# A change to a kernel

A Trainium2 kernel in raw Bass. Each change is traced through the code before it is run; then its result is given, and at the end why.

## The inputs

From the reference program:

~~~python
D_MODEL = 1024
BATCH = 1
SEQ = 256
DEPTH = 2
DN_ALPHA = (2.0 * DEPTH) ** 0.25
DN_BETA = (8.0 * DEPTH) ** -0.25
LN_EPS = 1e-5
RWKV_WIDTH = D_MODEL // 2
RWKV_HEAD = 64
RWKV_HEADS = RWKV_WIDTH // RWKV_HEAD
RWKV_W_RANK = 64
RWKV_A_RANK = 64
RWKV_G_RANK = 128
RWKV_GN_EPS = 1e-5 * RWKV_HEAD
RWKV_COLS = 3 * RWKV_WIDTH + RWKV_W_RANK + RWKV_A_RANK + RWKV_G_RANK
MLSTM_WIDTH = D_MODEL // 2
MLSTM_HEAD = 128
MLSTM_HEADS = MLSTM_WIDTH // MLSTM_HEAD
MLSTM_CONV = 4
MLSTM_CHUNK = 64
MLSTM_COLS = 4 * MLSTM_WIDTH + 2 * MLSTM_HEADS
FOX_HEAD = 64
FOX_HEADS = D_MODEL // FOX_HEAD
FOX_WIDTH = FOX_HEADS * FOX_HEAD
FOX_QBLOCK = 128
FOX_COLS = 4 * FOX_WIDTH + FOX_HEADS
PEER_HEADS = 8
PEER_NKEYS = 128
PEER_EXPERTS = PEER_NKEYS * PEER_NKEYS
PEER_TOPK = 16
PEER_DKEY = 256
PEER_DHALF = PEER_DKEY // 2
PEER_TOKBLOCK = 128
kernel_name = 'hybrid_rwkv7_mlstm_fox_peer'
~~~

The reference program's inputs, by name, type and shape:

~~~text
x: float32 [1, 256, 1024]
l0_w_in: float32 [1024, 3848]
l0_rwkv_mu: float32 [1792]
l0_rwkv_w0: float32 [512]
l0_rwkv_w_up: float32 [64, 512]
l0_rwkv_a0: float32 [512]
l0_rwkv_a_up: float32 [64, 512]
l0_rwkv_g_up: float32 [128, 512]
l0_rwkv_k_k: float32 [512]
l0_rwkv_k_a: float32 [512]
l0_rwkv_r_k: float32 [8, 64]
l0_rwkv_ln_g: float32 [8, 64]
l0_rwkv_ln_b: float32 [8, 64]
l0_mlstm_conv_w: float32 [4, 1024]
l0_mlstm_conv_b: float32 [1024]
l0_mlstm_ig_b: float32 [4]
l0_mlstm_fg_b: float32 [4]
l0_mlstm_hn_g: float32 [4, 128]
l0_mlstm_hn_b: float32 [4, 128]
l0_w_out: float32 [1024, 1024]
l0_ln1_g: float32 [1024]
l0_ln1_b: float32 [1024]
l0_peer_wq: float32 [1024, 2048]
l0_peer_k1: float32 [8, 128, 128]
l0_peer_k2: float32 [8, 128, 128]
l0_peer_u: float32 [16384, 1024]
l0_peer_v: float32 [16384, 1024]
l0_ln2_g: float32 [1024]
l0_ln2_b: float32 [1024]
l1_w_in: float32 [1024, 4112]
l1_fox_qn_g: float32 [16, 64]
l1_fox_kn_g: float32 [16, 64]
l1_fox_f_b: float32 [16]
l1_w_out: float32 [1024, 1024]
l1_ln1_g: float32 [1024]
l1_ln1_b: float32 [1024]
l1_peer_wq: float32 [1024, 2048]
l1_peer_k1: float32 [8, 128, 128]
l1_peer_k2: float32 [8, 128, 128]
l1_peer_u: float32 [16384, 1024]
l1_peer_v: float32 [16384, 1024]
l1_ln2_g: float32 [1024]
l1_ln2_b: float32 [1024]
~~~

## The kernel

This version passes the check below. Parts that the changes do not touch are left out, as marked.

~~~python
from contextlib import ExitStack
import concourse.bass as bass
from concourse import mybir
F32 = mybir.dt.float32
U32 = mybir.dt.uint32
ALU = mybir.AluOpType
ACT = mybir.ActivationFunctionType
AX_X = mybir.AxisListType.X
P = 128
D = 1024
SEQ = 256
NB = SEQ // P
# ... lines 13 to 18 left out
CH = 64
NCH = SEQ // CH
RWKV_COLS = 3 * RW + 64 + 64 + 128
MW = 512
MH, MN = 4, 128
LEVELS = [2, 4, 8, 16, 32]
# ... lines 25 to 28 left out
SLOTS = EH * TOPK
GROUPS = 4
FIRST_GROUPS = ((0, 1), (1, 2), (2, 4), (4, 6), (6, 8))
RING = 8
UNROLL = 16
DIAGS = 4
HALF_RING = RING // 2
# ... lines 36 to 42 stand in the diff
WRING = 3
BIG = 3.0e38
def unit_heads():
    return [(b, 2 * q + odd) for b in range(NB) for odd in range(2) for q in range(RH // 2)]
UNITS = unit_heads()
UNIT = {bh: u for u, bh in enumerate(UNITS)}
def parameter_rows():
    rows, at = {}, 0
    for name, n in (("mu", RWKV_COLS // P), ("w0", RT), ("a0", RT), ("k_k", RT), ("k_a", RT), ("r_k", RT),
                    ("ln_g", RT), ("ln_b", RT), ("conv_w", 4 * 8), ("conv_b", 8), ("hn_g", MH), ("hn_b", MH),
                    ("qn_g", 8), ("kn_g", 8)):
        rows[name] = (at, n)
        at += n
    return rows, at
def attention_plan(b):
    order = []
    for s in range(FH + 3):
        if s < FH:
            order.append(("att", FH * b + s))
        if 2 <= s < FH + 2:
            order.append(("att_turn", FH * b + s - 2))
        if s >= 3 and (s - 3) % 2:
            order.append(("att_out", (FH * b + s - 3) // 2))
    return order
NORMS = [(0, 0), (0, 1), (1, 0), (2, 0), (1, 1), (2, 1), (3, 0), (3, 1)]
# ... lines 68 to 77 stand in the diff
        if c < NB:
            plan.append(("hnum", 2))
    plan += [("y_turn", 4), ("mix_out", 4)]
    plan += [("x_turn", 4), ("peer_q", 1), ("key_turn", 4)]
    for h in range(EH):
        plan += [("peer_q", 1)] * (0 < h < EH - 1) + [("peer_s", 1)] + [("peer_q", 1)] * (h == 0)
    plan.append(("experts", 2))
    for b in range(NB):
        if b == 0:
            plan.append(("key_turn", 4))
        plan += [("x_turn", 2), ("fox_qk", 4), ("fox_v", 2), ("fox_og", 2), ("fox_f", 1), ("fox_rms", 4)]
        plan += [(name, 1) for name, _ in attention_plan(b)]
        plan += [("mix_out", 2), ("x_turn", 2)] + [("peer_q", 1), ("peer_s", 1)] * GROUPS + [("experts", 2)]
    plan += [("experts", 2)]
    return plan
def build(nc, T, out):
    ROWS, NROWS = parameter_rows()
    ctx = ExitStack()
    with ctx:
# ... lines 97 to 99 left out
        def S(name):
            if name not in sems:
                sems[name] = ctx.enter_context(nc.semaphore(name))
            return sems[name]
# ... lines 104 to 114 left out
        for name, k in order:
            if name == "experts":
                shared, at = 6, 6 + k % 2
            else:
                at = turn % shared
# ... lines 120 to 125 left out
        def claim(pe, name, k):
            if former[(name, k)]:
                before, i = former[(name, k)]
                pe.wait_ge(S(before + "_taken"), i + 1)
            return bank(name, k)
        def await_filled(eng, name, k):
            eng.wait_ge(S("banks_filled"), fills[(name, k)])
        def full(eng, name, k):
            await_filled(eng, name, k)
            return bank(name, k)
        ident = sb("ident", [P, P])
# ... lines 137 to 139 left out
        level_mask = sb("level_mask", [P, 6, P])
        level_one = sb("level_one", [P, P])
# ... lines 142 to 147 left out
        small = sb("small", [P, 4])
        cexp = sb("cexp", [P, 6])
        def par(name, i=0):
            at, n = ROWS[name]
            return pars[:, at + i:at + i + 1]
# ... lines 153 to 160 left out
        A = sb("arena", [P, ARENA])
        def cut(at, n):
            assert at + n <= ARENA, (at, n)
            return A[:, at:at + n]
        strips = []
        def add_strips(w, c0, c1, name, first, per):
            for i, c in enumerate(range(c0, c1, STRIP)):
                strips.append((T[w][:, c:min(c + STRIP, c1)].rearrange("(k p) n -> p k n", p=P),
                               min(STRIP, c1 - c), name, first + (int(i * per) if per < 1 else (i + 1) * per - 1)))
# ... lines 170 to 177 stand in the diff
        for b in range(NB):
            add_strips("l1_w_in", 0, 2 * D, "fox_qk", 4 * b, 0.5)
            add_strips("l1_w_in", 2 * D, 3 * D, "fox_v", 2 * b, 0.5)
            add_strips("l1_w_in", 3 * D, 4 * D, "fox_og", 2 * b, 0.5)
            strips_before_f.append(len(strips))
            add_strips("l1_w_in", 4 * D, 4 * D + FH, "fox_f", b, 1)
            add_strips("l1_w_out", 0, D, "mix_out", 4 + 2 * b, 0.5)
            add_strips("l1_peer_wq", 0, 2048, "peer_q", 8 + 4 * b, 0.5)
        strip_at = [0]
        def next_strip(pe):
            n = strip_at[0]
            strip_at[0] += 1
            pe.wait_ge(S(f"strip_loaded{n % WRING}"), 16 * (n // WRING + 1))
            return wring[:, n % WRING]
# ... lines 192 to 195 left out
        waup, gup = cut(3584, RW), cut(4096, RW)
        mq_all, mk_all, mv_all, mo_all = (cut(4608 + 1024 * i, 1024) for i in range(4))
        AR = cut(8704, 2048).rearrange("p (t b two n) -> p t b two n", t=RT, b=NB, two=2)
        beta_all, kappa_all, g_all, bonus_all = (cut(10752 + 1024 * i, 1024) for i in range(4))
        v_tok = cut(14848, 1024).rearrange("p (b c) -> p b c", b=NB)
        beta_tok = cut(0, 1024).rearrange("p (b c) -> p b c", b=NB)
        kappa_tok = cut(1024, 1024).rearrange("p (b c) -> p b c", b=NB)
# ... lines 203 to 209 stand in the diff
        conv_sig = lambda t: cut(33312 + 1024 * t, 1024)
        states = [cut(at, RT * RN).rearrange("p (t n) -> p t n", t=RT) for at in (35872, 30208)]
        h_tok = mq_all
        yT = cut(8704, 2048).rearrange("p (k n) -> p k n", k=KT)
        mr = sb("mrows", [P, 6, SEQ])
        pend = sb("pend", [P, RT, NCH])
        gcol = sb("gcol", [P, 4 * MH])
# ... lines 217 to 228 left out
        i16f = cut(33024, 256).rearrange("p (h two k) -> p h two k", h=EH, two=2)
# ... lines 230 to 253 left out
        RS = cut(30720, 2048).rearrange("p (t n) -> p t n", t=16)
# ... lines 255 to 261 left out
        class Steps:
            def __init__(self, eng, name):
                self.eng, self.sem, self.n = eng, S(name), 0
            def then(self, ins):
                ins.then_inc(self.sem, 1)
                self.n += 1
            def settle(self):
                self.eng.wait_ge(self.sem, self.n)
# ... lines 270 to 272 left out
        def _(sp):
            used = [0]
            def load_strips(n):
                for _ in range(n):
# ... lines 277 to 279 left out
                    if i >= WRING:
                        await_filled(sp, strips[i - WRING][2], strips[i - WRING][3])
# ... lines 282 to 286 left out
            for name, src in srcs:
                at, n = ROWS[name]
                sp.dma_start(prows[at:at + n, :], R2(src)).then_inc(S("params_loaded"), 16)
            for name, src in (("r_k", "l0_rwkv_r_k"), ("ln_g", "l0_rwkv_ln_g"), ("ln_b", "l0_rwkv_ln_b"),
                              ("qn_g", "l1_fox_qn_g"), ("kn_g", "l1_fox_kn_g")):
                at, n = ROWS[name]
                sp.dma_start(prows[at:at + n, :], T[src].rearrange("(t h) n -> t (h n)", h=2)).then_inc(S("params_loaded"), 16)
            at, n = ROWS["conv_w"]
            sp.dma_start(prows[at:at + n, :], T["l0_mlstm_conv_w"].rearrange("j (t c) -> (j t) c", c=P)).then_inc(S("params_loaded"), 16)
            at, n = ROWS["conv_b"]
            sp.dma_start(prows[at:at + n, :], R2(T["l0_mlstm_conv_b"])).then_inc(S("params_loaded"), 16)
            for name in ("hn_g", "hn_b"):
                at, n = ROWS[name]
                sp.dma_start(prows[at:at + n, :], T["l0_mlstm_" + name]).then_inc(S("params_loaded"), 16)
            sp.wait_ge(S("constants"), 1)
            for i, lo, name, n in ((0, 0, "l0_mlstm_ig_b", MH), (1, 0, "l0_mlstm_fg_b", MH), (2, 0, "l1_fox_f_b", FH),
                                   (2, 64, "l1_fox_f_b", FH)):
                sp.dma_start(small[lo:lo + n, i:i + 1], T[name].rearrange("(h o) -> h o", o=1)).then_inc(S("small_loaded"), 16)
# ... lines 305 to 335 left out
        def _(pool):
# ... lines 337 to 362 left out
            for i, m in enumerate([1] + LEVELS):
                v = level_mask[:, i, :].rearrange("p (g two m) -> p g two m", two=2, m=m)
                st.then(pool.memset(v[:, :, 0, :], 0.0))
            v = level_one[:].rearrange("p (g two) -> p g two", two=2)
            st.then(pool.memset(v[:, :, 1], 0.0))
            st.settle()
            for i in range(2):
                keep(score_mask[:, i, CH:P], [[0, CH]], -CH, 1)
            for i, m in enumerate([1] + LEVELS):
                v = level_mask[:, i, :].rearrange("p (g two m) -> p g two m", two=2, m=m)[:, :, 1, :]
                keep(v, [[-2 * m, P // (2 * m)], [0, m]], 0, 1)
            v = level_one[:].rearrange("p (g two) -> p g two", two=2)[:, :, 0]
            keep(v, [[-2, P // 2]], -1, 1)
            st.settle()
            for i, m in enumerate([1] + LEVELS):
                v = level_mask[:, i, :].rearrange("p (g two m) -> p g two m", two=2, m=m)[:, :, 1, :]
                keep(v, [[2 * m, P // (2 * m)], [0, m]], m - 1, -1)
            v = level_one[:].rearrange("p (g two) -> p g two", two=2)[:, :, 0]
# ... lines 381 to 386 stand in the diff
                pool.indirect_dma_start(out=ring[:, j, :], out_offset=None, in_=tab,
                                        in_offset=bass.IndirectOffsetOnAxis(ap=stage[:, k, j:j + 1], axis=0)
                                        ).then_inc(S(f"{row}{j}"), 16)
            staged = [0]
            def gathers(b, n, tab, ring, stage, row, per_turn, slot_free, chosen=None):
                def turn(i):
                    if chosen is not None:
# ... lines 394 to 418 left out
        def _(pe):
            mm, tp = nc.tensor.matmul, nc.tensor.transpose
            filled, nth = [0], {}
            def done(ins, name):
                assert fills[(name, nth.get(name, 0))] == filled[0] + 1
                nth[name] = nth.get(name, 0) + 1
                filled[0] += 1
                ins.then_inc(S("banks_filled"), 1)
# ... lines 427 to 433 left out
            def project(ps, w, c0, cols, tok=slice(0, SEQ)):
                for k in range(KT):
                    last = mm(ps, w[:, k, c0:c0 + cols], xT[:, k, tok], start=(k == 0), stop=(k == KT - 1))
                return last
            def mixer0():
# ... lines 439 to 469 left out
                two_tiles_a_strip("conv_in", 8)
                head_sums("bonus", 2)
                pe.wait_ge(S("scan_operands"), 1)
                for i, src in enumerate((v_all, beta_all, kappa_all)):
                    for b in range(NB):
                        ps = claim(pe, "token_turn", NB * i + b).rearrange("p (t n) -> p t n", t=RT)
                        for t in range(RT):
                            last = tp(ps[:, t, :], src[:, t * SEQ + b * P:t * SEQ + (b + 1) * P], ident[:])
                        done(last, "token_turn")
                for u in range(16):
                    b, h = UNITS[u]
                    t, lo = h // 2, 64 * (h % 2)
                    ps = claim(pe, "scores", u)
                    ar = AR[lo:lo + 64, t, b, :, :].rearrange("p two n -> p (two n)")
                    c = t * SEQ + b * P
                    mm(ps[:, 0:256], beta_all[lo:lo + 64, c:c + P], ar, start=True, stop=True)
                    done(mm(ps[:, 256:512], kappa_all[lo:lo + 64, c:c + P], ar, start=True, stop=True), "scores")
                for g in range(4):
                    ps = claim(pe, "ab", g).rearrange("p (u n) -> p u n", u=4)
                    for q in range(4):
                        u = 4 * g + q
                        b, h = UNITS[u]
                        t, lo = h // 2, 64 * (h % 2)
                        c = t * SEQ + b * P
# ... lines 494 to 532 stand in the diff
                    for b in range(NB):
                        c = (2 * i + b) * MH
                        last = tp(ps[:, c:c + MH], mr[0:MH, row, b * P:(b + 1) * P], ident[0:MH, 0:MH])
                done(last, "mrow_turn")
                for b in range(NB):
                    ps = claim(pe, "mv_turn", b).rearrange("p (h n) -> p h n", h=MH)
                    for h in range(MH):
                        last = tp(ps[:, h, :], mv_all[:, h * SEQ + b * P:h * SEQ + (b + 1) * P], ident[:])
                    done(last, "mv_turn")
                for i in range(2):
                    ps = claim(pe, "mx_row", i)
                    for q in range(2):
                        h = 2 * i + q
                        last = mm(ps[:, q * SEQ:(q + 1) * SEQ], ident[0:MH, h:h + 1].to_broadcast([MH, P]),
                                  mr[0:MH, 4, :], start=True, stop=True)
                    done(last, "mx_row")
                for h in range(MH):
                    ps = claim(pe, "qk", h)
                    q, k = mq_all[:, h * SEQ:(h + 1) * SEQ], mk_all[:, h * SEQ:(h + 1) * SEQ]
                    mm(ps[:, 0:SEQ], k[:, 0:P], q, start=True, stop=True)
                    done(mm(ps[:, SEQ:SEQ + P], k[:, P:SEQ], q[:, P:SEQ], start=True, stop=True), "qk")
                def values(b):
                    for i in range(2):
                        pe.wait_ge(S("qk_taken"), 2 * i + 2)
                        ps = claim(pe, "hnum", 2 * b + i).rearrange("p (q n) -> p q n", q=2)
                        for q in range(2):
                            h = 2 * i + q
                            for s in range(b + 1):
                                c = b * P if s == 0 else SEQ
# ... lines 562 to 568 stand in the diff
                    if c:
                        pe.wait_ge(S("state_ready"), c)
                    ps = claim(pe, "seq_x", c)
                    chunk_rows(c, ps, 0, [(2, v_tok[:, b, :])], "seq_x")
                    ps = claim(pe, "seq_u", c)
                    pe.wait_ge(S("seq_x_taken"), c + 1)
                    for h in range(RH):
                        last = mm(ps[rows, h * RN:(h + 1) * RN], DT[rows, UNIT[(b, h)], rows],
# ... lines 577 to 579 left out
                    if c < NCH - 1:
                        ps = claim(pe, "seq_s", c).rearrange("p (t n) -> p t n", n=RN)
                        for h in range(RH):
                            t, hp = h // 2, 64 * (h % 2)
                            cols = slice(h * RN, (h + 1) * RN)
                            mm(ps[hp:hp + 64, t, :], kappa_tok[rows, b, cols], v_tok[rows, b, cols], start=True, stop=False)
                            last = mm(ps[hp:hp + 64, t, :], beta_tok[rows, b, cols], seq_u[rows, cols], start=False, stop=True)
                        done(last, "seq_s")
                    ps = claim(pe, "seq_y", c)
# ... lines 589 to 710 left out
                def rows(self, count):
                    for r in range(self.done, min(self.done + count, ROWS2)):
                        self.row(r)
# ... lines 714 to 782 left out
            pe.sem_inc(S("v_rows_done"), HALF_RING)
# ... lines 784 to 792 left out
        def _(act):
            st = Steps(act, "scalar_step")
            af = nc.scalar.activation
            def taken(ins, name):
                ins.then_inc(S(name + "_taken"), 1)
            def copy(out_, in_):
                return nc.scalar.copy(out_, in_)
            ZERO, ONE, EPS_LN, EPS_RWKV, EPS_FOX = (cexp[:, i:i + 1] for i in range(5))
            def root(ready, n, ap, bias, scale, sem):
                act.wait_ge(S(ready), n)
                af(ap, ap, ACT.Sqrt, bias=bias, scale=scale).then_inc(S(sem), 1)
# ... lines 804 to 810 left out
            def mixer0():
# ... lines 812 to 822 left out
                af(xwa[0:64, :], xwa[0:64, :], ACT.Tanh).then_inc(S("lora_squashed"), 1)
                for name, dst, bias in (("lora_w", logw, "w0"), ("lora_a", a_all, "a0")):
                    for half in range(2):
                        ps = full(act, name, half)
                        for q in range(2):
                            t = 2 * half + q
                            last = af(dst[:, t * SEQ:(t + 1) * SEQ], ps[:, q * SEQ:(q + 1) * SEQ], ACT.Sigmoid,
                                      bias=par(bias, t), scale=1.0)
                        taken(last, name)
                for half in range(2):
                    taken(copy(g_all[:, half * 512:(half + 1) * 512], full(act, "lora_g", half)), "lora_g")
                for half in range(2):
                    taken(af(tmp[:, half * 512:(half + 1) * 512], full(act, "kk_norm", half), ACT.Sqrt, bias=ZERO), "kk_norm")
                act.wait_ge(S("cum_ready"), 1)
                af(pfull, cumw, ACT.Exp)
                af(pinv, cumw, ACT.Exp, scale=-1.0)
                act.wait_ge(S("cum_ready"), 2)
                af(pprev, pprev, ACT.Exp).then_inc(S("decays"), 1)
                for t in range(8):
                    ps = full(act, "conv_in", t)[:, 0:SEQ]
                    dst = cut(4608 + t * SEQ, SEQ)
                    af(dst, ps, ACT.Identity, bias=par("conv_b", t), scale=par("conv_w", 24 + t)).then_inc(S("conv_scaled"), 1)
                for i, dst in enumerate((v_tok, beta_tok, kappa_tok)):
                    for b in range(NB):
                        taken(copy(dst[:, b, :], full(act, "token_turn", NB * i + b)), "token_turn")
# ... lines 848 to 872 stand in the diff
                    act.wait_ge(S("mx_clamped"), h + 1)
                    af(scT[:, h, :], scT[:, h, :], ACT.Exp).then_inc(S("m_weights"), 1)
                def turned(k, half, b):
                    g, bias = (("ln_g", "ln_b"), ("hn_g", "hn_b"))[half]
                    ps = full(act, "y_turn", k)
                    for t in range(RT):
                        last = af(yT[:, 4 * half + t, b * P:(b + 1) * P], ps[:, t * P:(t + 1) * P], ACT.Identity,
                                  bias=par(bias, t), scale=par(g, t))
                    taken(last, "y_turn")
                for c in range(NCH):
                    if c == NB:
                        root("head_var", 1, stat[:, 1, 0:NB * MH], EPS_LN, 1.0 / MN, "head_std")
                    rows = slice(CH * (c % 2), CH * (c % 2) + CH)
                    taken(copy(seq_x[rows, :], full(act, "seq_x", c)[rows, :]), "seq_x")
                    taken(af(seq_u[rows, :], full(act, "seq_u", c)[rows, :], ACT.Copy, scale=-1.0), "seq_u")
# ... lines 888 to 913 left out
            def activate(l, b):
# ... lines 915 to 917 left out
                af(g, g, ACT.Exp).then_inc(S("gate_exp"), 1)
                act.wait_ge(S("hidden"), n + 1)
                af(ga[:, b, :], hid[:, b, :], ACT.Gelu).then_inc(S("gelued"), 1)
# ... lines 921 to 924 left out
                def rows(self, count):
                    for r in range(self.done, min(self.done + count, ROWS2)):
                        act.wait_ge(S("v_rows_done"), ROWS2 * self.n + r + 1)
                        af(diag[:, r % DIAGS, :], ident[:], ACT.Copy, scale=ga[:, self.b, 2 * r:2 * r + 1]
                           ).then_inc(S("diags_made"), 1)
                    self.done = min(self.done + count, ROWS2)
# ... lines 931 to 945 left out
            def mixer1(b):
                tok = slice(b * P, (b + 1) * P)
                wide = lambda ps: ps.rearrange("p (t n) -> p t n", n=P)
# ... lines 949 to 960 left out
                copy(fw[:, :, 64:64 + FH], wring[:, n % WRING, :, 0:FH]).then_inc(S("f_weights"), 1)
# ... lines 962 to 965 left out
                af(fl, fl, ACT.Ln, bias=ONE).then_inc(S("f_log"), 1)
# ... lines 967 to 969 left out
                for s in range(FH + 2):
                    if s < FH:
                        u = FH * b + s
                        act.wait_ge(S("logits_max"), u + 1)
                        if s >= 4:
                            await_filled(act, "att_turn", u - 4)
                        af(prob[:, u % 4, 0:w], lg[:, u % 4, 0:w], ACT.Exp, bias=amax[:, u:u + 1], scale=1.0,
                           accum_out=asum[:, u:u + 1]).then_inc(S("exped"), 1)
                    if s >= 2:
                        u = FH * b + s - 2
                        ps = full(act, "att_turn", u)
                        if s - 2 >= 4:
                            await_filled(act, "att_out", (u - 4) // 2)
# ... lines 983 to 1013 left out
        def _(dve):
            v = nc.vector
            st = Steps(dve, "vector_step")
            tt, ts, stt = v.tensor_tensor, v.tensor_scalar, v.scalar_tensor_tensor
# ... lines 1018 to 1020 left out
            def taken(ins, name):
                ins.then_inc(S(name + "_taken"), 1)
            def layer_norm(e):
# ... lines 1024 to 1036 left out
                tt(xres[:, b, :], xres[:, b, :], ln_par[:, 1, :], ALU.add).then_inc(S("x_normed"), 1)
                dve.wait_ge(S("x_normed"), e + 1)
            def head_norm(x, scratch, at, groups, n, norms, sem):
# ... lines 1040 to 1042 left out
                wide = lambda s: s.rearrange("p (g o) -> p g o", o=1).to_broadcast([P, groups, n])
# ... lines 1044 to 1047 left out
                v.tensor_reduce(ss, q, AX_X, ALU.add).then_inc(S("head_var"), 1)
                dve.wait_ge(S("head_std"), norms)
                go(v.reciprocal(ss, ss))
                tt(g, g, wide(ss), ALU.mult).then_inc(S(sem), 1)
            def log_sigmoid(z, t, o, ready, logged, n=1):
                stt(t, z, -1.0, z, ALU.mult, ALU.max).then_inc(S(ready), 1)
                dve.wait_ge(S(logged), n)
                go(stt(o, z, 0.0, t, ALU.min, ALU.subtract))
            def mlstm_values(b):
                for i in range(2):
# ... lines 1058 to 1064 left out
                    for q in range(2):
                        c = b * 512 + (2 * i + q) * MN
                        ins = ts(h_tok[:, c:c + MN], ps[:, q, 0:MN], d[:, q:q + 1], None, ALU.mult)
# ... lines 1068 to 1070 left out
            def mlstm_rows():
                dve.wait_ge(S("gates_in_taken"), 1)
                rows = [mr[0:MH, i, :] for i in range(6)]
                log_sigmoid(rows[1], rows[3], rows[1], "m_abs", "m_log")
                go(v.tensor_tensor_scan(rows[3], ones[0:MH, :], rows[1], 0.0, ALU.mult, ALU.add))
                go(tt(rows[2], rows[0], rows[3], ALU.subtract))
                go(v.tensor_tensor_scan(rows[4], rows[2], rows[2], 0.0, ALU.max, ALU.max))
                go(tt(rows[5], rows[3], rows[4], ALU.add))
                go(ts(rows[5], rows[5], -1.0, None, ALU.mult))
                ts(rows[4], rows[4], -1.0, None, ALU.mult).then_inc(S("m_neg"), 1)
                dve.wait_ge(S("conv_sigmoid"), 1)
                stt(mq_all, mq_all, float(MN) ** -0.5, conv_sig(0), ALU.mult, ALU.mult).then_inc(S("silu"), 1)
                dve.wait_ge(S("conv_sigmoid"), 2)
                tt(mk_all, mk_all, conv_sig(1), ALU.mult).then_inc(S("silu"), 1)
                dve.wait_ge(S("silu"), 2)
            def mixer0():
# ... lines 1087 to 1090 left out
                ts(one_mu[:], pars[:, 0:14], -1.0, 1.0, ALU.mult, ALU.add).then_inc(S("one_mu"), 1)
# ... lines 1092 to 1100 left out
                tt(tmp, kk_all, kk_all, ALU.mult).then_inc(S("head_products"), 1)
                dve.wait_ge(S("lora_w_taken"), 2)
                go(ts(logw, logw, -float(2.718281828459045 ** -0.5), None, ALU.mult))
                for i in range(RT * NCH):
                    ins = v.tensor_tensor_scan(cumw[:, i * CH:(i + 1) * CH], ones[:, 0:CH], logw[:, i * CH:(i + 1) * CH], 0.0,
# ... lines 1106 to 1108 left out
                ins.then_inc(S("cum_ready"), 1)
                dve.wait_ge(S("cum_ready"), 1)
                tt(pprev, cumw, logw, ALU.subtract).then_inc(S("cum_ready"), 1)
# ... lines 1112 to 1121 left out
                for t in range(RT):
                    c = slice(t * SEQ, (t + 1) * SEQ)
                    ins = stt(tmp[:, c], r_all[:, c], par("r_k", t), k_all[:, c], ALU.mult, ALU.mult)
                ins.then_inc(S("head_products"), 1)
# ... lines 1126 to 1129 left out
                st.then(tt(AR[:, :, :, 1, :], view(r_all), view(pfull), ALU.mult))
                go(tt(beta_all, kk_all, a_all, ALU.mult))
                st.then(tt(beta_all, beta_all, pinv, ALU.mult))
                tt(kappa_all, k_all, pinv, ALU.mult).then_inc(S("scan_operands"), 1)
                for t in range(8):
                    dve.wait_ge(S("conv_scaled"), t + 1)
                    ps = full(dve, "conv_in", t)
                    for back in (1, 2, 3):
                        dst = cut(4608 + t * SEQ, SEQ)[:, back:SEQ]
                        ins = stt(dst, ps[:, 0:SEQ - back], par("conv_w", 8 * (3 - back) + t), dst, ALU.mult, ALU.add)
                        if back < 3:
                            go(ins)
                        else:
                            taken(ins, "conv_in")
                for half in range(2):
                    c = slice(half * 512, (half + 1) * 512)
                    taken(tt(bonus_all[:, c], full(dve, "bonus", half), v_all[:, c], ALU.mult), "bonus")
                for u in range(16):
                    ps = full(dve, "scores", u).rearrange("p (f n) -> p f n", f=2)
                    taken(tt(SC[:, u, :, :].rearrange("p (f g) n -> p f (g n)", f=2), ps,
                             score_mask[:].rearrange("p g n -> p (g n)").unsqueeze(1).to_broadcast([P, 2, 2 * P]), ALU.mult),
                          "scores")
                dve.wait_ge(S("scores_taken"), 16)
                wide = lambda m: m.unsqueeze(1).to_broadcast([P, 4, P])
# ... lines 1154 to 1187 stand in the diff
                    ps = full(dve, "mx_row", i)
                    for q in range(2):
                        h = 2 * i + q
                        st.then(ts(scT[:, h, 0:SEQ], ps[:, q * SEQ:(q + 1) * SEQ], gcol[:, h:h + 1], 0.0, ALU.add, ALU.min))
                        ins = ts(scT[:, h, SEQ:SEQ + P], ps[:, q * SEQ + P:(q + 1) * SEQ], gcol[:, MH + h:MH + h + 1], 0.0,
                                 ALU.add, ALU.min)
                        if q == 0:
                            st.then(ins)
                    taken(ins, "mx_row")
                    dve.wait_ge(S("mx_row_taken"), i + 1)
                    dve.sem_inc(S("mx_clamped"), 2)
                for h in range(MH):
                    dve.wait_ge(S("m_weights"), h + 1)
                    go(tt(scT[:, h, :], scT[:, h, :], causal_st[:], ALU.mult))
                    taken(tt(scT[:, h, :], full(dve, "qk", h)[:, 0:384], scT[:, h, :], ALU.mult), "qk")
                for c in range(NCH):
                    b, rows = c // 2, slice(CH * (c % 2), CH * (c % 2) + CH)
                    if c < NCH - 1:
# ... lines 1206 to 1212 left out
                        tt(state, state, pend[:, :, c:c + 1].to_broadcast([P, RT, RN]), ALU.mult).then_inc(S("state_ready"), 1)
# ... lines 1214 to 1227 left out
                tt(ym, ym, mo_all, ALU.mult).then_inc(S("h_mixed"), 1)
# ... lines 1229 to 1234 left out
                dve.sem_inc(S("mixed"), 1)
# ... lines 1236 to 1262 left out
            def route(l, b, groups, between):
                vv = v16.rearrange("p (h two) k -> p h two k", two=2)
                iv = i16.rearrange("p (h two) k -> p h two k", two=2)
                cv = cand.rearrange("p h (i j) -> p h i j", i=TOPK)
                scratch, cscratch = scr.rearrange("p (i n) -> p i n", i=16), scr.rearrange("p (h n) -> p h n", h=EH)
                iota = iota16[:].unsqueeze(1).unsqueeze(1)
                down = lambda x: x.unsqueeze(3).to_broadcast([P, nh, TOPK, TOPK])
                across = lambda x: x.unsqueeze(2).to_broadcast([P, nh, TOPK, TOPK])
                for g, (h0, h1) in enumerate(groups):
                    nh = h1 - h0
                    meanwhile = lambda: between(g)
                    hs, js, slots = slice(h0, h1), slice(2 * h0, 2 * h1), slice(TOPK * h0, TOPK * h1)
                    dve.wait_ge(S("peer_s_taken"), EH + GROUPS * b + h1 // 2 if l else h1)
                    top16(sc[:, 0 if l else b, js, :], scratch[:, js, :], v16[:, js, :], i16[:, js, :], 2 * nh, meanwhile)
                    st.then(v.tensor_copy(i16f[:, hs], iv[:, hs]))
                    go(tt(cv[:, hs], down(vv[:, hs, 0, :]), across(vv[:, hs, 1, :]), ALU.add))
                    top16(cand[:, hs, :], cscratch[:, hs, :], csc[:, hs, :], pos[:, hs, :], nh, meanwhile)
                    pf = pos[:, hs, :].rearrange("p h k -> p (h k)")
                    st.then(ts(hilo_u[:, 0, slots], pf, 4, None, ALU.logical_shift_right))
                    go(ts(hilo_u[:, 1, slots], pf, 15, None, ALU.bitwise_and))
                    go(v.tensor_copy(hilo.rearrange("p w h k -> p w (h k)")[:, :, slots], hilo_u[:, :, slots]))
                    for w in range(2):
                        go(tt(onehot[:, hs], down(hilo[:, w, hs, :]), iota.to_broadcast([P, nh, TOPK, TOPK]), ALU.is_equal))
                        meanwhile()
                        go(tt(onehot[:, hs], onehot[:, hs], across(i16f[:, hs, w, :]), ALU.mult))
                        go(v.tensor_reduce(e12[:, w, hs].rearrange("p h k -> p (h k)"),
                                           onehot[:, hs].rearrange("p h k j -> p (h k) j"), AX_X, ALU.add))
                    ef = e12.rearrange("p w h k -> p w (h k)")
                    go(stt(eidf[:, slots], ef[:, 0, slots], float(NK), ef[:, 1, slots], ALU.mult, ALU.add))
                    v.tensor_copy(eid[:, b, slots], eidf[:, slots]).then_inc(S("experts_chosen"), nh)
                g = gate[:, b, :].rearrange("p (h k) -> p h k", h=EH)
                tt(g, csc, csc[:, :, 0:1].to_broadcast([P, EH, TOPK]), ALU.subtract).then_inc(S("gate_shifted"), 1)
            def weigh(l, b):
# ... lines 1296 to 1301 left out
                tt(ga[:, b, :], ga[:, b, :], gate[:, b, :], ALU.mult).then_inc(S("weights"), 1)
            class Adds:
# ... lines 1304 to 1308 left out
                def row(self, r, turn=0):
# ... lines 1310 to 1314 left out
                    for c, x in enumerate(halves(self.b)):
                        dve.wait_ge(S(f"half_sums{c}"), turn * (UNROLL // 2) + (g + HALF_RING))
                        stt(x, ring_v[:, j, c * 512:(c + 1) * 512], w, x, ALU.mult, ALU.add).then_inc(S(f"half_sums{c}"), 1)
                def rows(self, count):
                    for r in range(self.done, min(self.done + count, ROWS2)):
                        self.row(r)
                    self.done = min(self.done + count, ROWS2)
# ... lines 1322 to 1335 left out
            def dots(l, b):
# ... lines 1337 to 1350 left out
                dve.sem_inc(S("hidden"), 1)
            class Dots:
                def __init__(self, l, b):
                    self.n, self.b, self.s = 2 * l + b, b, 0
                def rows(self, count):
                    for s in range(self.s, min(self.s + count, SLOTS)):
                        j = s % RING
                        dve.wait_ge(S(f"u_row{j}"), 16 * (SLOTS // RING * self.n + s // RING + 1))
                        v.tensor_tensor_reduce(out=ring_u[:, j, :], in0=ring_u[:, j, :], in1=xres[:, self.b, :], scale=1.0,
                                               scalar=0.0, op0=ALU.mult, op1=ALU.add, accum_out=hid[:, self.b, s:s + 1]
                                               ).then_inc(S("u_rows_done"), 1)
                    self.s = min(self.s + count, SLOTS)
                def finish(self):
                    self.rows(SLOTS)
                    dve.wait_ge(S("u_rows_done"), SLOTS * (self.n + 1) + RING)
                    dve.sem_inc(S("hidden"), 1)
            def mixer1(b, dot):
                v.memset(fw, 0.0).then_inc(S("f_zeroed"), 1)
                dot.rows(DOT_ROWS[0])
                for i in range(4):
                    dve.wait_ge(S("fox_qk_taken"), 4 * b + i + 1)
                    src = qc[:, 4 * i:4 * i + 4, :] if i < 2 else kc[:, 4 * i - 8:4 * i - 4, b * P:(b + 1) * P]
                    tt(SQ[:, 4 * i:4 * i + 4, :], src, src, ALU.mult).then_inc(S("squares"), 1)
# ... lines 1374 to 1383 left out
                for t in range(16):
                    gain = par("qn_g", t) if t < 8 else kn8[:, t - 8:t - 7]
                    x = qc[:, t, :] if t < 8 else kc[:, t - 8, b * P:(b + 1) * P]
                    ins = stt(x, x, gain, RS[:, t, :], ALU.mult, ALU.mult)
                    if t < 15:
                        st.then(ins)
                ins.then_inc(S("qk_normed"), 1)
                dot.rows(DOT_ROWS[2])
                w = P * (b + 1)
                for s in range(FH + 4):
                    if s < FH:
# ... lines 1395 to 1398 left out
                        taken(v.tensor_tensor_reduce(out=lg[:, u % 4, 0:w], in0=ps, in1=causal_ts[:, SEQ + P - w:SEQ + P],
                                                     scale=1.0, scalar=-BIG, op0=ALU.add, op1=ALU.max,
# ... lines 1401 to 1409 left out
                    if s >= 4 and s % 2 == 0:
                        i = (FH * b + s - 4) // 2
                        t = i % 8
                        taken(tt(oT[:, t, :], full(dve, "att_out", i)[:, 0:P], ogT[:, t, :], ALU.mult), "att_out")
                    dot.rows(DOT_ROWS[3])
                dve.wait_ge(S("att_out_taken"), 8 * b + 8)
                dve.sem_inc(S("mixed"), 1)
                dot.finish()
            def mixer1_tail(b):
                weigh(b, 1 - b)
                adds = Adds(b, 1 - b)
                for i in range(2):
                    adds.rows(EARLY_ROWS)
                    x = xres[:, b, i * 512:(i + 1) * 512]
                    taken(stt(x, x, ALPHA, full(dve, "mix_out", 4 + 2 * b + i), ALU.mult, ALU.add), "mix_out")
                dve.wait_ge(S("mix_out_taken"), 6 + 2 * b)
                layer_norm(3 + 2 * b)
                adds.rows(AFTER_NORM)
                route(1, b, [(2 * g, 2 * g + 2) for g in range(GROUPS)], lambda g: adds.rows(ROUTE_ROWS))
                adds.finish()
            dve.sem_inc(S("u_rows_done"), RING)
            for c in range(2):
                dve.sem_inc(S(f"half_sums{c}"), HALF_RING)
# ... lines 1433 to 1439 stand in the diff
            route(0, 1, [(2 * g, 2 * g + 2) for g in range(GROUPS)], lambda g: adds.rows(ROUTE_ROWS))
            adds.finish()
            layer_norm(2)
            mixer1(0, Dots(0, 1))
            mixer1_tail(0)
            layer_norm(4)
# ... lines 1446 to 1468 left out
~~~

## The check

Each version is built for the chip and then run in the instruction-level simulator with its race detector on. The run must end, and the outputs must be finite and agree with the reference within bounds. A version can fail by a data race, a semaphore race, a deadlock, NaN or inf, wrong values, a read of memory that it has not written, or a refusal by the build. The simulator fills memory that was never written with NaN and refuses most reads of bytes that still belong to an earlier tile.

## Change 1, to the kernel above

~~~diff
--- before.py
+++ after.py
@@ -36,7 +36,7 @@
 ROWS2 = SLOTS // 2
 DOT_ROWS = (40, 30, 4, 3)
 ROUTE_ROWS = 1
-EARLY_ROWS = 2
+EARLY_ROWS = 3
 AFTER_NORM = 6
 TAIL_ROWS = 4
 STRIP = 256
@@ -68,10 +68,10 @@
 NORM_LOADS = [sum(NORMS[i][0] != NORMS[i - 1][0] for i in range(1, e + 1)) + 1 for e in range(len(NORMS))]
 def bank_plan():
     plan = [("x_turn", 4), ("params", 1), ("rwkv_in", 14), ("lora_w", 2), ("lora_a", 2), ("lora_g", 2), ("kk_norm", 2),
-            ("conv_in", 8), ("bonus", 2), ("token_turn", 6), ("scores", 16), ("ab", 4), ("vo_in", 4), ("gates_in", 1)]
+            ("conv_in", 8), ("bonus", 2), ("token_turn", 6), ("scores", 16), ("ab", 4), ("gates_in", 1), ("vo_in", 4)]
     for m in LEVELS:
         plan.append(("inv_t", 4))
-        plan.append(("inv_d", 4 if m == LEVELS[-1] else 8))
+        plan.append(("inv_d", 4))
     plan += [("mrow_turn", 1), ("mv_turn", 2), ("mx_row", 2), ("qk", 4)]
     for c in range(NCH):
         plan += [("seq_x", 1), ("seq_u", 1)] + ([("seq_s", 1)] if c < NCH - 1 else []) + [("seq_y", 1)]
@@ -170,8 +170,8 @@
         M0 = RWKV_COLS
         add_strips("l0_w_in", 0, M0, "rwkv_in", 0, 2)
         add_strips("l0_w_in", M0, M0 + 2 * MW, "conv_in", 0, 2)
+        add_strips("l0_w_in", M0 + 4 * MW, M0 + 4 * MW + 2 * MH, "gates_in", 0, 1)
         add_strips("l0_w_in", M0 + 2 * MW, M0 + 4 * MW, "vo_in", 0, 1)
-        add_strips("l0_w_in", M0 + 4 * MW, M0 + 4 * MW + 2 * MH, "gates_in", 0, 1)
         add_strips("l0_w_out", 0, D, "mix_out", 0, 1)
         add_strips("l0_peer_wq", 0, 2048, "peer_q", 0, 1)
         strips_before_f = []
@@ -203,7 +203,9 @@
         y_tok = cut(2048, 1024)
         SC = cut(15872, 8192).rearrange("p (u f n) -> p u f n", u=16, f=4)
         a_all, logw, cumw, pinv, pprev, pfull, kk_all, tmp = (cut(24064 + 1024 * i, 1024) for i in range(8))
-        Dm, DT, Tm, LM = (cut(24064 + 2048 * i, 2048).rearrange("p (u n) -> p u n", u=16) for i in range(4))
+        DT, Tm, LM = (cut(26112 + 2048 * i, 2048).rearrange("p (u n) -> p u n", u=16) for i in range(3))
+        DC = cut(24064, 2048).rearrange("p (two u n) -> p two u n", two=2, u=16)
+        Tc = cut(34848, 1024).rearrange("p (u n) -> p u n", u=16)
         vaug = cut(32256, NB * MH * 132).rearrange("p (b h n) -> p b h n", b=NB, h=MH)
         scT = cut(33312, MH * 384).rearrange("p (h n) -> p h n", h=MH)
         seq_x, seq_u = cut(34848, RW), cut(35360, RW)
@@ -381,6 +383,8 @@
             keep(v, [[2, P // 2]], 1, -1)
             st.settle()
             pool.sem_inc(S("constants"), 1)
+            pool.wait_ge(S("scan_operands"), 1)
+            pool.memset(Tm, 0.0).then_inc(S("t_zeroed"), 1)
             def gather(tab, ring, stage, j, k, row, free, value):
                 pool.wait_ge(free, value)
                 pool.sem_inc(S("gathers_issued"), 1)
@@ -494,39 +498,34 @@
                         last = mm(ps[:, q, :], AR[lo:lo + 64, t, b, 0, :], beta_all[lo:lo + 64, c:c + P],
                                   start=True, stop=True)
                     done(last, "ab")
+                w = next_strip(pe)
+                ps = claim(pe, "gates_in", 0)
+                project(ps[0:MH, 0:SEQ], w, 0, MH)
+                done(project(ps[0:MH, SEQ:2 * SEQ], w, MH, MH), "gates_in")
                 for t in range(4):
                     w = next_strip(pe)
                     ps = claim(pe, "vo_in", t)
                     for q in range(2):
                         last = project(ps[:, q * SEQ:(q + 1) * SEQ], w, P * q, P)
                     done(last, "vo_in")
-                w = next_strip(pe)
-                ps = claim(pe, "gates_in", 0)
-                project(ps[0:MH, 0:SEQ], w, 0, MH)
-                done(project(ps[0:MH, SEQ:2 * SEQ], w, MH, MH), "gates_in")
-                nt = nd = 0
                 for i, m in enumerate(LEVELS):
                     last_level = m == LEVELS[-1]
                     for g in range(4):
                         pe.wait_ge(S("merge_ready"), 4 * i + g + 1)
-                        ps = claim(pe, "inv_t", nt).rearrange("p (u n) -> p u n", u=4)
+                        ps = claim(pe, "inv_t", 4 * i + g)[:, 0:4 * CH].rearrange("p (u n) -> p u n", u=4)
                         for q in range(4):
-                            last = mm(ps[:, q, :], LM[:, 4 * g + q, :], Dm[:, 4 * g + q, :], start=True, stop=True)
+                            last = mm(ps[:, q, :], LM[:, 4 * g + q, :], DC[:, 0, 4 * g + q, :], start=True, stop=True)
                         done(last, "inv_t")
-                        nt += 1
                     for g in range(4):
                         pe.wait_ge(S("inv_t_taken"), 4 * i + g + 1)
-                        if not last_level:
-                            ps = claim(pe, "inv_d", nd).rearrange("p (u n) -> p u n", u=4)
-                            for q in range(4):
-                                last = mm(ps[:, q, :], DT[:, 4 * g + q, :], Tm[:, 4 * g + q, :], start=True, stop=True)
-                            done(last, "inv_d")
-                            nd += 1
-                        ps = claim(pe, "inv_d", nd).rearrange("p (u n) -> p u n", u=4)
+                        pe.wait_ge(S("d_copied"), 4 * (i - 1) + g + 3 if i else 2)
+                        ps = claim(pe, "inv_d", 4 * i + g).rearrange("p (two u n) -> p two u n", two=2, u=4)
                         for q in range(4):
-                            last = mm(ps[:, q, :], Tm[:, 4 * g + q, :], DT[:, 4 * g + q, :], start=True, stop=True)
+                            u = 4 * g + q
+                            if not last_level:
+                                mm(ps[:, 0, q, :], DT[:, u, :], Tc[:, u, :], start=True, stop=True)
+                            last = mm(ps[:, 1, q, :], Tm[:, u, :], DC[:, 1, u, :], start=True, stop=True)
                         done(last, "inv_d")
-                        nd += 1
                 pe.wait_ge(S("m_rows"), 1)
                 ps = claim(pe, "mrow_turn", 0)
                 for i, row in enumerate((2, 5)):
@@ -562,7 +561,7 @@
                                 last = mm(ps[:, q, 0:MN + 1], scT[:, h, c:c + P], vaug[:, s, h, 0:MN + 1],
                                           start=(s == 0), stop=(s == b))
                         done(last, "hnum")
-                pe.wait_ge(S("inv_d_taken"), nd)
+                pe.wait_ge(S("inv_d_taken"), 4 * len(LEVELS))
                 for c in range(NCH):
                     b, lo = c // 2, CH * (c % 2)
                     rows = slice(lo, lo + CH)
@@ -848,25 +847,36 @@
                 act.wait_ge(S("conv_in_taken"), 8)
                 for t in range(2):
                     af(conv_sig(t), cut(4608 + t * 1024, 1024), ACT.Sigmoid).then_inc(S("conv_sigmoid"), 1)
+                act.wait_ge(S("small_loaded"), 64)
+                ps = full(act, "gates_in", 0)
+                af(mr[0:MH, 0, :], ps[0:MH, 0:SEQ], ACT.Identity, bias=small[0:MH, 0:1], scale=1.0)
+                taken(af(mr[0:MH, 1, :], ps[0:MH, SEQ:2 * SEQ], ACT.Identity, bias=small[0:MH, 1:2], scale=1.0), "gates_in")
+                act.wait_ge(S("m_abs"), 1)
+                st.then(af(mr[0:MH, 3, :], mr[0:MH, 3, :], ACT.Exp, scale=-1.0))
+                st.settle()
+                af(mr[0:MH, 3, :], mr[0:MH, 3, :], ACT.Ln, bias=ONE[0:MH]).then_inc(S("m_log"), 1)
+                act.wait_ge(S("m_neg"), 1)
+                af(mr[0:MH, 5, :], mr[0:MH, 5, :], ACT.Exp).then_inc(S("m_rows"), 1)
                 for t in range(2):
                     taken(copy(mv_all[:, t * 512:(t + 1) * 512], full(act, "vo_in", t)), "vo_in")
                 for t in range(2):
                     taken(af(mo_all[:, t * 512:(t + 1) * 512], full(act, "vo_in", 2 + t), ACT.Sigmoid), "vo_in")
-                act.wait_ge(S("small_loaded"), 64)
-                ps = full(act, "gates_in", 0)
-                af(mr[0:MH, 0, :], ps[0:MH, 0:SEQ], ACT.Identity, bias=small[0:MH, 0:1], scale=1.0)
-                taken(af(mr[0:MH, 1, :], ps[0:MH, SEQ:2 * SEQ], ACT.Identity, bias=small[0:MH, 1:2], scale=1.0), "gates_in")
+                act.wait_ge(S("t_zeroed"), 1)
+                act.wait_ge(S("d_begun"), 1)
+                for at in (0, CH):
+                    copy(DC[at:at + CH, 1, :, :], DT[at:at + CH, :, at:at + CH]).then_inc(S("d_copied"), 1)
                 for i in range(len(LEVELS)):
                     for g in range(4):
-                        taken(copy(Tm[:, 4 * g:4 * g + 4, :], full(act, "inv_t", 4 * i + g).rearrange("p (u n) -> p u n", u=4)),
-                              "inv_t")
-                    if i == 1:
-                        act.wait_ge(S("m_abs"), 1)
-                        st.then(af(mr[0:MH, 3, :], mr[0:MH, 3, :], ACT.Exp, scale=-1.0))
-                        st.settle()
-                        af(mr[0:MH, 3, :], mr[0:MH, 3, :], ACT.Ln, bias=ONE[0:MH]).then_inc(S("m_log"), 1)
-                        act.wait_ge(S("m_neg"), 1)
-                        af(mr[0:MH, 5, :], mr[0:MH, 5, :], ACT.Exp).then_inc(S("m_rows"), 1)
+                        us = slice(4 * g, 4 * g + 4)
+                        ps = full(act, "inv_t", 4 * i + g)[:, 0:4 * CH].rearrange("p (u n) -> p u n", u=4)
+                        for at in (0, CH):
+                            copy(Tm[at:at + CH, us, at:at + CH], ps[at:at + CH])
+                        taken(copy(Tc[:, us, :], ps), "inv_t")
+                    if i + 1 < len(LEVELS):
+                        for g in range(4):
+                            us = slice(4 * g, 4 * g + 4)
+                            act.wait_ge(S("inv_d_taken"), 4 * i + g + 1)
+                            copy(DT[CH:P, us, CH:P], DC[CH:P, 1, us, :]).then_inc(S("d_copied"), 1)
                 for b in range(NB):
                     taken(copy(vaug[:, b, :, 0:MN], full(act, "mv_turn", b).rearrange("p (h n) -> p h n", h=MH)), "mv_turn")
                 for h in range(MH):
@@ -1154,34 +1164,44 @@
                 for g in range(4):
                     us = slice(4 * g, 4 * g + 4)
                     ps = full(dve, "ab", g).rearrange("p (u n) -> p u n", u=4)
-                    taken(stt(Dm[:, us, :], ps, -1.0, wide(level_one[:]), ALU.mult, ALU.mult), "ab")
+                    for at in (0, CH):
+                        own = lambda x: x[at:at + CH, at:at + CH].unsqueeze(1).to_broadcast([CH, 4, CH])
+                        ins = stt(DC[at:at + CH, 0, us, :], ps[at:at + CH, :, at:at + CH], -1.0, own(level_one), ALU.mult, ALU.mult)
+                        if at == 0:
+                            st.then(ins)
+                    taken(ins, "ab")
                     st.then(stt(DT[:, us, :], SC[:, us, 0, :], -1.0, wide(level_mask[:, 0, :]), ALU.mult, ALU.mult))
                 dve.wait_ge(S("ab_taken"), 4)
                 st.settle()
-                nd = 0
                 for g in range(4):
                     us = slice(4 * g, 4 * g + 4)
-                    st.then(tt(Dm[:, us, :], Dm[:, us, :], wide(ident[:]), ALU.add))
                     st.then(tt(DT[:, us, :], DT[:, us, :], wide(ident[:]), ALU.add))
+                for at in (0, CH):
+                    st.then(tt(DC[at:at + CH, 0, :, :], DC[at:at + CH, 0, :, :],
+                               ident[at:at + CH, at:at + CH].unsqueeze(1).to_broadcast([CH, 16, CH]), ALU.add))
+                st.settle()
+                dve.sem_inc(S("d_begun"), 1)
+                def merge_operand(i, g):
+                    us = slice(4 * g, 4 * g + 4)
+                    tt(LM[:, us, :], SC[:, us, 0, :], wide(level_mask[:, i + 1, :]), ALU.mult).then_inc(S("merge_ready"), 1)
+                for g in range(4):
+                    merge_operand(0, g)
+                mlstm_rows()
+                dve.wait_ge(S("d_copied"), 2)
                 for i, m in enumerate(LEVELS):
                     for g in range(4):
                         us = slice(4 * g, 4 * g + 4)
-                        if i:
-                            await_filled(dve, "inv_t", 4 * (i - 1) + g)
-                        tt(LM[:, us, :], SC[:, us, 0, :], wide(level_mask[:, i + 1, :]), ALU.mult).then_inc(S("merge_ready"), 1)
-                    for g in range(4):
-                        us = slice(4 * g, 4 * g + 4)
-                        for which in ((DT,) if m == LEVELS[-1] else (Dm, DT)):
-                            if which is Dm:
-                                await_filled(dve, "inv_d", nd + 1)
-                            ps = full(dve, "inv_d", nd).rearrange("p (u n) -> p u n", u=4)
-                            if i == 0:
-                                st.settle()
-                            taken(tt(which[:, us, :], which[:, us, :], ps, ALU.subtract), "inv_d")
-                            nd += 1
-                    dve.wait_ge(S("inv_d_taken"), nd)
-                    if i == 1:
-                        mlstm_rows()
+                        ps = full(dve, "inv_d", 4 * i + g).rearrange("p (two u n) -> p two u n", two=2, u=4)
+                        far = DT[0:CH, us, 0:CH]
+                        if m == LEVELS[-1]:
+                            tt(far, far, ps[0:CH, 1], ALU.subtract)
+                            far = DT[CH:P, us, CH:P]
+                            taken(tt(far, far, ps[CH:P, 1], ALU.subtract), "inv_d")
+                        else:
+                            tt(far, far, ps[0:CH, 1], ALU.subtract)
+                            taken(tt(DC[:, :, us, :], DC[:, :, us, :], ps, ALU.subtract), "inv_d")
+                            merge_operand(i + 1, g)
+                dve.wait_ge(S("inv_d_taken"), 4 * len(LEVELS))
                 taken(v.tensor_copy(gcol[:], full(dve, "mrow_turn", 0)[:, 0:16]), "mrow_turn")
                 dve.wait_ge(S("mrow_turn_taken"), 1)
                 for i in range(2):
@@ -1433,7 +1453,7 @@
             dve.sem_inc(S("dots_kept"), 2)
             mixer0()
             dot = Dots(0, 0)
-            route(0, 0, FIRST_GROUPS, lambda g: dot.rows(1 if g else 0))
+            route(0, 0, FIRST_GROUPS, lambda g: dot.rows(min(g, 2)))
             dot.finish()
             weigh(0, 0)
             adds = Adds(0, 0)
~~~

### Trace

1. The hunks in order.
 - `EARLY_ROWS` goes from 2 to 3.
 - The bank plan puts `gates_in` before `vo_in`, and `inv_d` becomes 4 per level.
 - The strip list swaps `gates_in` and `vo_in`.
 - The arena replaces `Dm` by `DC` (24064, 2048 columns) and adds `Tc` (34848, 1024 columns). `DT`, `Tm` and `LM` are cut again.
 - Pool clears `Tm` and raises `t_zeroed`.
 - PE projects the gates earlier, multiplies by `DC` and `Tc`, and waits on `d_copied`.
 - The later PE wait becomes `inv_d_taken` at 20.
 - ACT moves the gate rows forward, copies diagonal blocks, and writes `Tm` and `Tc`.
 - DVE builds `DC`, calls `mlstm_rows()` before the level loop, and raises `d_begun` and `merge_ready`.
 - The first route's dot quota becomes `min(g, 2)`.

2. `EARLY_ROWS`: `adds.rows(EARLY_ROWS)` clamps at `ROWS2`, and `adds.finish()` follows the route in the tail. ACT's row class waits on `v_rows_done` counts for its own share. Only the split of the rows moves, as far as the printed lines show.

3. Bank plan and strips. Do plan and PE agree? Per level PE fills `inv_t` four times, then `inv_d` four times, indexed `4 * i + g`. Five levels give 20 of each, and the plan adds 4 and 4 for each of `[2, 4, 8, 16, 32]`. PE takes the gates strip first, then four `vo_in` strips, as the strip list now says. The assert in `done` holds.

4. Cuts.
 - `DT` is at 26112, `Tm` at 28160 and `LM` at 30208, ending at 32256, the same addresses as before.
 - `DC` is 2 x 16 x 64 = 2048 columns in the place of `Dm`.
 - `Tc` covers 34848 to 35872. Which other names own that range? `seq_x` and `seq_u` cover exactly it, and they are filled only after PE reaches the scan, later in PE order than the last `Tc` read.
 - `scT` ends at 33312 + 1536 = 34848, so it does not touch `Tc`.
 - `conv_sig(1)` is `cut(33312 + 1024 * t, 1024)` with t = 1, so 34336 to 35360. It shares 34848 to 35360 with `Tc`, which is groups 0 and 1. Step 9 follows this.

5. Pool's memset of `Tm`. Are the old tenants of 28160 to 30208, `pprev` and `pfull`, still being read? `scan_operands` is raised by the `kappa_all` write, behind the `AR` writes on DVE, and VectorE is strict FIFO. ACT's writes of those rows precede DVE's reads through `decays`. ACT waits `t_zeroed` at 1 before it copies into the diagonal blocks of `Tm`, so the off-diagonal zeros exist before PE reads `Tm`.

6. `d_copied` counts. ACT raises it twice at the start, after `d_begun`, and once per group for the first four levels. PE waits `4 * (i - 1) + g + 3`: for i = 1, g = 0 that is 3, the first copy of level 0; for i = 4, g = 3 it is 18, the last one (2 + 16). One engine raises it, so no other increment can stand in. The counts agree.

7. `merge_ready` and the level loop. The four calls `merge_operand(0, g)` give 1 to 4, and level i gives `4 * (i + 1) + g + 1` behind the `DC` update on the same FIFO engine. PE waits `4 * i + g + 1` before reading `LM` and `DC[:, 0]`. Is `LM` overwritten while PE reads it? DVE rewrites group g only after `inv_d` of `4 * i + g` is filled, which PE issues after all `inv_t` of that level, and matmuls complete in program order. On the last level `DT[CH:P]` was last written by ACT, and the PE wait on `d_copied` stands before the fill that DVE awaits.

8. Could the moved gate work deadlock? DVE enters `mlstm_rows()` after four `merge_ready` increments and waits `gates_in_taken`. ACT reaches that after the conv sigmoids, then waits `m_abs` and `m_neg`, which DVE raises in that order. DVE's later `d_copied` wait needs `vo_in`, which PE fills before `inv_t`. None of these waits loops back. New operands are legal in kind: ACT and DVE read PSUM, partition ranges start at 0 or 64, and an `inv_d` bank holds 2 x 4 x 64 = 512 fp32 values.

9. Back to the shared columns. Who reads `conv_sig(1)` last, and what holds the `Tc` write behind it? The reader is `tt(mk_all, mk_all, conv_sig(1), ALU.mult).then_inc(S("silu"), 1)` at the end of `mlstm_rows()`, after `m_neg`. The writer is `taken(copy(Tc[:, us, :], ps), "inv_t")` on ACT with i = 0, g = 0 and 1. Everything ACT waits on between `m_neg` and that copy:
 - `vo_in` fills, from PE only;
 - `t_zeroed`, from Pool after `scan_operands`;
 - `d_begun`, raised by DVE before `mlstm_rows()`;
 - the `inv_t` fill of index 0 and 1.

10. Does the `inv_t` fill carry the order through PE? PE waits `merge_ready` at 1 and 2 there, both raised before `mlstm_rows()`, plus the `_taken` counts of the former bank owners. Counting eight shared banks back, those are `ab` and `gates_in` turns; any owner close enough is raised before or without the `silu` step. `gates_in_taken` comes from ACT itself and precedes the reads. The printed PE lines from the gates to `inv_t` hold no `silu` wait, and ACT's hunk has none either. DVE's own `dve.wait_ge(S("silu"), 2)` holds only DVE.

11. Is the old order lost by the move? Formerly those columns next took `scT`, written by DVE after its own `silu` wait, or `seq_x` much later. `Tc` is a new tenant, written by ACT at level 0. In time, ACT spends roughly four 512-column passes while DVE does two 1024-column passes, so the values may well survive. The engines are unsynchronised processors, and the Trainium skill's architecture overview calls unsynced access to one memory a real hazard. From level 1 on, the `inv_t` fills depend on DVE having left `mlstm_rows()`, so only level 0 is exposed.

12. The dot quota: `min(g, 2)` gives 0 in group 0, then 1, then 2 per call; the number of calls inside `top16` is in left-out lines. `dot.finish()` takes the remaining slots.

13. Weighing. Counts, banks and the wait graph hold in the lines above. The fault is an unordered pair in SBUF columns 34848 to 35360 of the arena: DVE reading `conv_sig(1)` against ACT writing `Tc` at level 0. It exists on every schedule as a missing order, whether or not values are damaged. The forecast is a data race reported by the detector.

Verdict before the run: it fails with a data race (chance of passing: 7 in 100).

### Result

The version failed with a data race.

~~~text
RaceCondition: Single-core race (core 0)
WRITE(arena) without proper synchronization with prior op READ(arena) which is DVE instruction #132, but this WRITE is only synchronized with DVE instructions through #130.
Prior Instruction I-6216 : DVE TensorTensor wait:S[conv_sigmoid]>=2 out=[dt.float32@arena_set+5632:[[36352, 128], [1, 1024]]] in=[dt.float32@arena_set+5632:[[36352, 128], [1, 1024]], dt.float32@arena_set+34336:[[36352, 128], [1, 1024]]] op=AluOpType.mult  update:S[silu]++1
Current Instruction I-5028 : ACT TensorCopy out=[dt.float32@arena_set+34848:[[36352, 128], [1, 256]]] in=[dt.float32@psum_set+2048:[[4096, 128], [1, 256]]]  update:S[inv_t_taken]++1
~~~

## Trying a fix

Step 9 found this pair: I-6216, DVE #132, reads `conv_sig(1)` at arena 34336, while ACT's I-5028 writes `Tc` group 0 at 34848, synchronised only through DVE #130. ACT must await `silu` at 2 before its level loop, covering group 1 too.

~~~diff
--- before.py
+++ after.py
@@ -864,4 +864,5 @@
                 act.wait_ge(S("t_zeroed"), 1)
                 act.wait_ge(S("d_begun"), 1)
+                act.wait_ge(S("silu"), 2)
                 for at in (0, CH):
                     copy(DC[at:at + CH, 1, :, :], DT[at:at + CH, :, at:at + CH]).then_inc(S("d_copied"), 1)
~~~

The second `silu` increment belongs to the `mk_all` read itself, so every `Tc` write now follows it. DVE needs only `gates_in_taken`, `m_log` and `conv_sigmoid` to reach that increment, plus work that precedes the level loop; ACT raises all three before the new wait, so no cycle appears. No printed line consumes or resets `silu`. The remaining risk is a later fault that the race hid, such as the changed row quotas against left-out ring code. Chance of passing: 85 in 100.

The patched version passed the check.

The run confirms that the added wait cures the race; the patched version was not run on a chip. Only the `Tc` writes of groups 0 and 1 need the order. The wait also holds ACT's two `DC` copies, which share no bytes with `conv_sig(1)`, so they can no longer run beside the two `silu` products at the end of `mlstm_rows()`; below those copies the wait would serve too. No part of the change is lost. The row and dot quotas passed with the rest, untested alone.

## Why change 1 failed

Two engines' accesses to the same bytes need an order if one of them is a write, a rule that comes from the message; the Trainium skill's architecture overview calls unsynced access a real hazard, so a chip could compute `mk_all` from overwritten values (not run). The change cut `Tc` over part of `conv_sig(1)`, and at level 0 none of the waits before ACT's writes of groups 0 and 1 covers DVE's read of it in `mlstm_rows()`. Before the change ACT's level copies went to `Tm`, and the shared columns next took `seq_x`, filled only after PE's wait for the full `inv_d_taken` count, which DVE reached after `mlstm_rows()`.

The trace in hindsight. The trace's forecast of a data race was right. Step 9 decided it by listing ACT's waits between `m_neg` and the copy; step 10 closed the path through PE.

Step 11 is false in "Formerly those columns next took `scT`": `scT` is 33312 + 1536, so it ends at 34848, as step 4 says, and `seq_x` was next.

Step 10's "those are `ab` and `gates_in` turns" misstates the owners for fills 0 and 1. Eight turns back are `ab` 1 and `ab` 2; `gates_in` precedes `inv_t` 3. The message's PSUM offset 2048, bank 4 in fp32 elements, fits.

Step 11's timing estimate is a guess that omits ACT's two `DC` copies. Steps 2, 10 and 12 touch left-out lines. The run of the patched version ends, so the deadlock doubt of step 8 is settled for the simulator.

To carry over. When a new buffer is cut from a shared arena, list every name that overlaps its columns, and for each earlier read or write of them, on another engine or on the writer's own, find the wait, the chain of waits or the explicit drain that puts every new write to the shared bytes behind it. A semaphore raised earlier in the reader's routine does not cover its later reads.
